# A change to a kernel

A Trainium2 kernel in Tile. Each change is traced through the code before it is run; then its result is given, and at the end why.

## The inputs

From the reference program:

~~~python
D_MODEL = 1024
BATCH = 1
SEQ = 2048
DEPTH = 1
DEC_BATCH = 1
DEC_SEQ = 2048
PAST_LEN = 128
HEAD_DIM = 64
N_HEADS = 8
N_KV_HEADS = 2
Q_PER_KV = N_HEADS // N_KV_HEADS
ATTN_WIDTH = N_HEADS * HEAD_DIM
KV_WIDTH = N_KV_HEADS * HEAD_DIM
N_FGROUPS = 8
FGROUP_DIM = 64
F_WIDTH = N_FGROUPS * FGROUP_DIM
MIX_WIDTH = ATTN_WIDTH + F_WIDTH
IN_WIDTH = ATTN_WIDTH + 2 * KV_WIDTH + ATTN_WIDTH + F_WIDTH + F_WIDTH
PLE_DIM = 256
GRID_W = 64
Q_BLOCK = 128
ROPE_THETA = 10000.0
EPS = 1e-6
kernel_name = "hybrid_gqa_fnet_encoder"
_drawn_inputs = setup_inputs
def setup_inputs(seed: int = 0) -> dict:
    key = jax.random.key(seed)
    ks = jax.random.split(key, 16)
    f32 = jnp.float32
    nrm = lambda k, shape, s: jax.random.normal(k, shape, f32) * s
    return {
        "x_prompt": nrm(ks[0], (BATCH, SEQ, D_MODEL), 1.0),
        "x_sample": nrm(ks[1], (DEC_BATCH, DEC_SEQ, D_MODEL), 1.0),
        "p_prompt": nrm(ks[2], (DEPTH, BATCH, SEQ, PLE_DIM), 1.0),
        "p_sample": nrm(ks[3], (DEPTH, DEC_BATCH, DEC_SEQ, PLE_DIM), 1.0),
        "g_norm": 1.0 + nrm(ks[4], (DEPTH, D_MODEL), 0.02),
        "w_in": nrm(ks[5], (DEPTH, D_MODEL, IN_WIDTH), D_MODEL ** -0.5),
        "g_q": 1.0 + nrm(ks[6], (DEPTH, HEAD_DIM), 0.02),
        "g_k": 1.0 + nrm(ks[7], (DEPTH, HEAD_DIM), 0.02),
        "w_fmix": nrm(ks[8], (DEPTH, N_FGROUPS, FGROUP_DIM, FGROUP_DIM), FGROUP_DIM ** -0.5),
        "w_out": nrm(ks[9], (DEPTH, MIX_WIDTH, D_MODEL), MIX_WIDTH ** -0.5),
        "g_ple": 1.0 + nrm(ks[10], (DEPTH, D_MODEL), 0.02),
        "w_ple_gate": nrm(ks[11], (DEPTH, D_MODEL, D_MODEL), D_MODEL ** -0.5),
        "w_ple": nrm(ks[12], (DEPTH, PLE_DIM, D_MODEL), PLE_DIM ** -0.5),
        "g_final": 1.0 + nrm(ks[13], (D_MODEL,), 0.02),
    }
def setup_inputs(seed=0):
    import zlib
    import numpy as np
    out = dict(_drawn_inputs(seed))
    spreads = {}
    factors = {'g_norm': 7.738,
     'g_q': 8.0,
     'g_k': 8.0,
     'g_ple': 64.0,
     'g_final': 7.503,
     'p_prompt': 2.987,
     'p_sample': 2.979,
     'w_ple_gate': 4.461,
     'w_ple': 2.982}
    for name, (base, spread) in spreads.items():
        noise = np.random.default_rng([zlib.crc32(name.encode()), seed]).standard_normal(out[name].shape)
        drawn = base * np.exp(spread * noise) if base else spread * noise
        out[name] = __import__('jax').numpy.asarray(drawn.astype(out[name].dtype))
    for name, factor in factors.items():
        out[name] = (out[name] * factor).astype(out[name].dtype)
    return out
~~~

## The kernel

This version passes the check below. Parts that the changes do not touch are left out, as marked.

~~~python
import math
from contextlib import ExitStack
import numpy as np
import concourse.bass as bass
import concourse.tile as tile
import concourse.bass_isa as bass_isa
from concourse import mybir
F32 = mybir.dt.float32
F16 = mybir.dt.float16
I32 = mybir.dt.int32
AF = mybir.ActivationFunctionType
ALU = mybir.AluOpType
AX = mybir.AxisListType
PSUM = bass.MemoryType.PSUM
SEQ = 2048
DM = 1024
NT = 16
HD = 64
EPS = 1e-6
U_SC = 2.0 ** 8
W_EXP = 14
QK_EXP = 9
# ... lines 23 to 29 stand in the diff
NW = 14
AH = 2
FP = 2
# ... lines 33 to 35 left out
P32 = 7
WHOLE = 2 * NT - 2
STOPS = (6, 9, 12, 15, 18)
MB = 2
PAD = 6
# ... lines 41 to 47 stand in the diff
    order[8, :64] = 16 * p + 8
    for t in (0, 8):
        order[t, 64:] = (SEQ - order[t, :64]) % SEQ
    order[0, 64] = SEQ // 2
    p = np.arange(128)
    for t in range(1, 8):
# ... lines 54 to 111 stand in the diff
        c_dft1=c1.astype(f),
# ... lines 113 to 118 stand in the diff
    def __init__(self, ctx, tc, a, y):
        self.ctx, self.tc, self.nc = ctx, tc, tc.nc
        self.a, self.y = a, y
# ... lines 122 to 124 left out
        self.st = ep(tc.tile_pool(name="st", bufs=2))
# ... lines 126 to 129 left out
        self.dq, self.d1, self.nflush, self.bg = None, [], 0, iter(())
        self.slow, self.passed, self.step = [], set(), 0
        self.ahead = iter(())
        self.nw2k = 10
        self.sc = {}
        d = lambda n, s, t: nc.dram_tensor(n, s, t, kind="Internal").ap()
# ... lines 136 to 146 stand in the diff
        if self.grouped:
            p, n = (self.psF, "ps_f") if self.psX is None else (self.psG, "ps_g")
        elif self.psX is not None and self.nx % 8 < 5:
            p, n = self.psX, "ps_x"
        else:
            p, n = (self.psF, "ps_f") if self.nx % (8 if self.psX is not None else 3) % 5 == 2 else (self.psG, "ps_g")
        return p.tile([128, 512], F32, name=n)
    def group_bank(self):
        p, n = (self.psX, "ps_x") if self.psX is not None else (self.psG, "ps_g")
        return p.tile([128, 512], F32, name=n)
    def defer(self, fn, first=False):
# ... lines 158 to 161 left out
        def go():
            fn()
            tk[0] = self.nflush
        (self.d1 if first else self.dq).append(go)
        return tk
    def defer_slow(self, fn):
# ... lines 168 to 171 left out
        def go():
            fn()
            tk[0] = self.nflush - 1
# ... lines 175 to 177 left out
        for _ in range(min(n, len(self.slow))):
# ... lines 179 to 189 left out
    def after(self, ticket, more=0):
        while self.dq is not None and (ticket[0] is None or self.nflush <= ticket[0] + more):
            yield None
    def keep(self, name, shape, dt=F32):
        return self.const.tile(shape, dt, name=name, tag=name)
    def rsqrt(self, x, n, u="", e=None, st=None):
        st = st or self.st
        e = e or self.nc.vector
        tl = lambda m: st.tile([128, n], F32, name=f"rs{u}{n}_{m}", tag=f"rs{u}{n}_{m}", bufs=2)
# ... lines 199 to 217 left out
    def pow2(self, name, m, exp):
        nc, st = self.nc, self.st
        mm = st.tile([128, 1], F32, name="p2_mm")
        nc.gpsimd.partition_all_reduce(mm[:], m, 128, bass_isa.ReduceOp.max)
        return self.pow2_all(name, mm, exp)
    def pow2_all(self, name, mm, exp):
# ... lines 224 to 230 left out
        nc.vector.tensor_scalar(out=s[:].bitcast(I32), in0=p[:].bitcast(I32), scalar1=-1,
                                scalar2=(254 + exp) << 23, op0=ALU.mult, op1=ALU.add)
        nc.vector.tensor_scalar(out=i[:], in0=p[:], scalar1=2.0 ** -exp, scalar2=None, op0=ALU.mult)
# ... lines 234 to 236 left out
        self.nc.vector.tensor_scalar(out=t[:], in0=ap, scalar1=f, scalar2=None, op0=ALU.mult)
        return t
    def mul1(self, name, a, b):
# ... lines 240 to 245 stand in the diff
        def load(i):
            if i < 8 * len(blocks):
# ... lines 248 to 253 stand in the diff
        for b, (name, src, cols, g, dest) in enumerate(blocks):
            mx = st.tile([128, 8], F32, name="w_mx")
            for k in range(8):
                nc.vector.tensor_reduce(out=mx[:, k:k + 1], in_=sl[8 * b + k], op=ALU.max, axis=AX.X,
                                        apply_absolute_value=True)
                yield 0.0
            if g is not None:
# ... lines 261 to 265 left out
            mm = st.tile([128, 1], F32, name="p2_mm")
# ... lines 267 to 284 left out
    def weight_far(self, name, src, cols, g, pool):
        nc, st = self.nc, self.st
        sl, ahead, nk = {}, AH, src.shape[0] // 128
        def load(j):
            if j < 2 * nk:
                sl[j] = pool.tile([128, 512], F32, name="w_st", tag="w2k", bufs=self.nw2k)
# ... lines 291 to 301 left out
        mm = st.tile([128, 1], F32, name="p2_mm")
        def scale():
# ... lines 304 to 319 left out
        for _ in range(2):
# ... lines 321 to 334 left out
    def embed_rows(self, pool):
        nc, st = self.nc, self.st
        src = [self.a[n].rearrange("a o (t r) d -> r (a o t) d", t=NT) for n in ("p_prompt", "p_sample")]
        self.ptd = nc.dram_tensor("ptd", (2 * NT, 128, 4, 128), F16, kind="Internal").ap()
        self.pb = self.keep("pb", [128, 2 * NT])
        tl = {}
        def load(i):
            if i < NT:
                tl[i] = pool.tile([128, 2, 256], F32, name="p_in", tag="w2k", bufs=self.nw2k)
# ... lines 344 to 374 left out
    def mm(self, ps, lhs, rhs, n=512, ks=8):
        i = 0
        for k in range(ks):
            for ia, ib in SPLIT3:
                self.nc.tensor.matmul(ps, lhs(ia, k), rhs(ib, k), start=(i == 0), stop=(i == 3 * ks - 1))
                i += 1
            if k + 1 < ks:
# ... lines 382 to 390 stand in the diff
        self.gp = self.keep("gp", [128, 8])
        nc.gpsimd.dma_start(self.gn[:], a["g_norm"].rearrange("o (k p) -> p (o k)", p=128))
# ... lines 393 to 396 left out
        self.gb = {}
        for n in ("g_q", "g_k"):
# ... lines 399 to 405 stand in the diff
        nc, a, st = self.nc, self.a, self.st
        self.gqk = []
        for n in ("g_q", "g_k"):
            gb = self.gb[n]
            m = st.tile([128, 1], F32, name="g_m")
            nc.vector.tensor_reduce(out=m[:], in_=gb[:], op=ALU.max, axis=AX.X, apply_absolute_value=True)
            s, i = self.pow2_all(n, m, QK_EXP)
            self.sc[n] = i
# ... lines 414 to 416 left out
            for d in range(4):
                src = d ^ 1
                nc.vector.tensor_scalar(out=t[:, 64 + 16 * d:80 + 16 * d], in0=gb[:, 16 * src:16 * src + 16],
                                        scalar1=(ns if d % 2 == 0 else s)[:], scalar2=None, op0=ALU.mult)
            self.gqk.append(t)
# ... lines 422 to 440 stand in the diff
        st = self.st
        for n in ("q", "kv"):
            self.inv(n)
        for n in ("q", "kv"):
            t = self.mul1("sq_" + n, self.sc["inv_" + n][:], self.sc["inv_" + n][:])
            self.sc["ms_" + n] = self.scaled("ms_" + n, t[:], 1.0 / HD)
        t = self.mul1("qk_i", self.sc["g_q"][:], self.sc["g_k"][:])
        self.sc["s_scale"] = self.scaled("s_scale", t[:], HD ** -0.5)
        self.sc["s_nscale"] = self.scaled("s_nscale", t[:], -(HD ** -0.5))
    def inv(self, n):
        self.sc["inv_" + n] = self.scaled("inv_" + n, self.sc[n][:], 1.0 / U_SC)
# ... lines 452 to 474 left out
    def project(self, P, PU, W, early, later, wkv, wq, wf, wgf, wga, bg, mid):
        nc, st = self.nc, self.st
        CH, NC = 2, NT // 2
        order = [0] * NC + [1] * NC
        steps = [(s, order[:i].count(s)) for i, s in enumerate(order)]
        n = len(steps)
        v3 = lambda ap: ap.rearrange("p (h d) -> p h d", d=64)
        X, SU, R, HL, U, Z, QN, T1, QS, VL, RT, PQ, PK, KD, KS = ({} for _ in range(15))
        stores, stores_next = [], []
        ok = lambda j: j is not None and 0 <= j < n
        heads = (("q", slice(0, 8), 8, 0), ("kv", slice(8, 10), 2, 1))
# ... lines 486 to 503 left out
        def square_z(i):
            sq = P.tile([128, CH, 10, 64], F32, name="sq", tag="sq", bufs=1)
            nc.scalar.activation(sq[:], Z[i][0][:], AF.Square)
            return sq
        def newton(iq, iu, sq):
            ms = P.tile([128, 11 * CH], F32, name="n_ms", bufs=2)
# ... lines 510 to 542 left out
                U[i] = P.tile([128, CH, 2, 8, 128], F16, name="uc", bufs=3)
# ... lines 544 to 550 left out
        def mm_q(i, tt):
            PQ[i, tt] = self.bank()
            uc = U[i]
            self.drain(self.mm(PQ[i, tt][:], lambda b, k: uc[:, tt, b, k, :], lambda b, k: W["q"][:, b, k, :]))
        def mm_kv(i, tt):
            PK[i, tt] = self.bank()
            uc = U[i]
            self.drain(self.mm(PK[i, tt][:, :256], lambda b, k: uc[:, tt, b, k, :], lambda b, k: W["kv"][:, b, k, :],
                               256))
        def mm_tile(i, tt):
            s, c = steps[i]
            t = c * CH + tt
            if tt == 0:
                Z[i] = (P.tile([128, CH, 10, 64], F32, name="z", bufs=2),
                        P.tile([128, CH, 2, 64], F32, name="vs", bufs=2))
# ... lines 566 to 591 left out
        def rope_q(i):
            qn, t1, rt = QN.pop(i), T1[i], RT.pop(i)
            t2 = P.tile([128, CH, 10, 64], F32, name="t2", bufs=1)
# ... lines 595 to 618 left out
        def lo_q(i):
# ... lines 620 to 638 left out
            stores_next.append(lambda: self.last_stores.dma_start(self.kTd[s][:, :, c].rearrange("v p y r -> p v y r"), kT[:]))
        def sweep_part(us):
            while us > 0 and sweeps:
                try:
                    us -= next(sweeps[0])
                    if done:
                        done.append(True)
                        if len(done) % NBF == 0:
                            next(bg, None)
                        if len(done) % NBF == 2:
                            next(self.ahead, None)
# ... lines 650 to 657 stand in the diff
            hi_u(i)
            for tt in range(CH):
                lo_u(i, tt)
            if iq is not None:
# ... lines 662 to 665 left out
        def iteration(i):
            nonlocal stores, stores_next
            if ok(i + 4):
# ... lines 669 to 677 left out
            sq = square_z(i - 1) if ok(i - 1) else None
            if ok(i - 1) and i > 2:
                VL.pop((i - 1, 1))()
            if ok(i - 3):
                lo_q(i - 3)
            if ok(i - 2):
                rope_q(i - 2)
            rs = None
            if ok(i - 1) or ok(i + 2):
                rs = newton(i - 1 if ok(i - 1) else None, i + 2 if ok(i + 2) else None, sq)
            if ok(i):
                mm_tile(i, 0)
# ... lines 690 to 695 stand in the diff
            if ok(i + 2):
                hi_u(i + 2)
                for tt in range(CH):
                    lo_u(i + 2, tt)
            if ok(i + 4):
                load_x(i + 4, 1)
            if ok(i - 2):
                hi_q(i - 2)
            if ok(i):
                mm_tile(i, 1)
                append(i)
# ... lines 707 to 713 stand in the diff
                self.drain(self.ahead)
                self.last_stores = nc.gpsimd
# ... lines 716 to 719 left out
        def some(g, k):
            for _ in range(k):
# ... lines 722 to 766 left out
        for tt in range(CH):
            VL.pop((1, tt))()
        some(wga, 9)
        append(0)
        sweep_part(10.4)
# ... lines 772 to 774 left out
            f()
        del stores_next[:]
# ... lines 777 to 811 stand in the diff
            yield from self.mm(ps[:], lambda b, k: uc[:, tt, b, k, :], lambda b, k: W["gf"][:, b, k, :])
# ... lines 813 to 819 stand in the diff
        w2k = lambda n, k=512: pool.tile([128, 512], F32, name=n, tag="w2k", bufs=self.nw2k)
        n = CH * 128
        for r in range(4):
            ps = self.bank()
            yield from self.mm(ps[:, :n], lambda b, k: W["ga"][:, b, k, r * 128:(r + 1) * 128],
                               lambda b, k: uc[:, :, b, k, :], n)
            gt = w2k("gat")
            def more(r=r, gt=gt):
                nc.vector.tensor_reduce(out=self.tmax[s][:, c * 4 + r:c * 4 + r + 1], in_=gt[:, :n], op=ALU.max,
                                        axis=AX.X, apply_absolute_value=True)
                nc.gpsimd.dma_start(self.agd[s][1, r * 128:(r + 1) * 128, c * n:(c + 1) * n], gt[:, :n])
            self.silu2(gt[:, :n], ps[:, :n], self.sc["h_ga"], w2k("th"), more)
    def silu2(self, out, z, half, th, then):
        nc = self.nc
        n = out.shape[-1]
        nc.scalar.activation(th[:, :n], z, AF.Tanh, scale=half[:])
        self.defer(lambda: nc.vector.scalar_tensor_tensor(out=out, in0=th[:, :n], scalar=1.0, in1=z,
                                                          op0=ALU.add, op1=ALU.mult), True)
        self.defer(then)
# ... lines 839 to 857 stand in the diff
        def tiles(dma, i, y, dram, sb, load):
# ... lines 859 to 884 stand in the diff
                    todo.pop(0)()
        def mix(t, fT, fx):
# ... lines 887 to 898 stand in the diff
                    yield 0.86
            def both():
                for y in range(2):
                    nc.vector.tensor_tensor(out=fo[y][:], in0=ps[:], in1=fo[1][:],
                                            op=ALU.subtract if y else ALU.add)
                    nc.gpsimd.tensor_tensor(out=fo[y][:], in0=fo[y][:], in1=GF.pop((t, y))[:], op=ALU.mult)
            def fin():
                for y in range(2):
                    c = 2 * (t % 8) + y
                    nc.vector.tensor_reduce(out=self.fmax[t // 8][:, c:c + 1], in_=fo[y][:], op=ALU.max,
                                            axis=AX.X, apply_absolute_value=True)
                    tiles(nc.sync.dma_start, t, y, self.fod, fo[y], False)
            self.defer(both, True)
# ... lines 912 to 955 stand in the diff
    def unit_order(self):
        units = []
        for s in range(2):
            a, b = [[(s, kv, t) for t in range(NT)] for kv in range(2)]
            head, tail = (a[:LAG], []) if s else ([], b[NT - LAG:])
            a, b = a[len(head):], b[:NT - len(tail)]
            mix = sorted([((i + 0.5) / len(a), 0, x) for i, x in enumerate(a)] +
                         [((i + 0.5) / len(b) + 1e-3, 1, x) for i, x in enumerate(b)])
            units += head + [x for _, _, x in mix] + tail
        return units
    def attention(self, kvp):
# ... lines 967 to 969 left out
        last = {units[u][:2]: u for u in range(n)}
        kt, vt, Q, P, O, MX, ACC, AT, M4, S, MR, AR = ({} for _ in range(12))
# ... lines 972 to 984 left out
        def load_q(u):
# ... lines 986 to 988 left out
            src = self.qTd[s][t][:, 4 * kv:4 * kv + 4, :]
# ... lines 990 to 993 left out
        def scores(u, j):
            s, kv, t = units[u]
            P[u, j] = p = pool.tile([128, 2, 512], F32, name="p32", bufs=P32)
            k = kt[s, kv, j // 4]
            todo = [] if j else [(kone, MR.pop(u))]
# ... lines 999 to 1001 left out
            for i, (w, q) in enumerate(todo):
                for e in range(2):
                    sl = slice(64 * e, 64 * e + 64)
# ... lines 1005 to 1022 left out
        def maxima(u, k, first=False):
            s, kv, t = units[u]
            h, half = k // 2, k % 2
# ... lines 1026 to 1030 left out
            for c in range(2):
                sl = slice(64 * c, 64 * c + 64)
# ... lines 1033 to 1070 left out
                AT[u] = at = pool.tile([128, 2, 128], F32, name="at", bufs=2)
# ... lines 1072 to 1090 left out
        self.kvp = kvp
# ... lines 1092 to 1119 left out
        for g in range(8 * n + 7):
# ... lines 1121 to 1131 left out
            self.drain(lead(g))
# ... lines 1133 to 1155 left out
        sc, inv = self.pow2_all(f"mix{s}", b, W_EXP)
# ... lines 1157 to 1163 left out
        ps = self.bank()
        nc.tensor.matmul(ps[0:64, 0:128], m[:], self.ident[:], start=True, stop=True)
        r, mm = [st.tile([128, 4], F32, name=f"mx4{b}", bufs=1) for b in "rs"]
# ... lines 1167 to 1170 left out
        ps = self.bank()
# ... lines 1172 to 1176 left out
    def outp(self, pool0, ow, open_pool):
# ... lines 1178 to 1180 left out
        X, M, PT, HT, IN, TK, TM = ({} for _ in range(7))
        ok = lambda t: 0 <= t < N2
# ... lines 1183 to 1223 left out
        def out3(t, n):
            hT = HT[t]
            def fin(ps):
# ... lines 1227 to 1230 left out
                def products():
                    pp = self.bank()
                    self.drain(self.mm(pp[:], lambda b, k: PT[t][:, 2 * b + k, :], lambda b, k: wp[n][:, b, k, :],
# ... lines 1234 to 1295 left out
                sq = pool.tile([128, DM], F16, name="sq", bufs=1)[:]
# ... lines 1297 to 1386 left out
        first = load(0)
# ... lines 1388 to 1398 left out
        todo, held, started, due, tm, tk, t4 = [], [], [], [], [], {}, {}
# ... lines 1400 to 1422 left out
    def drain(self, g):
        for _ in g:
            pass
    def interleave(self, att, fill, total, steps):
        budget, done, n, live = 0.0, 0.0, float(steps), True
# ... lines 1428 to 1447 left out
    def run(self):
        nc, tc, a = self.nc, self.tc, self.a
        w_in = a["w_in"][0]
# ... lines 1451 to 1453 left out
        with pool("psA", 5, space=PSUM) as self.psX, pool("A", side="right") as A:
            with pool("A1", side="right") as A1:
# ... lines 1456 to 1467 left out
                for n in ("q", "kv"):
                    W[n] = A.tile([128, 2, 8, cols[n][1] - cols[n][0]], F16, name="wr_" + n)
# ... lines 1470 to 1473 left out
                WP = w_stack.enter_context(pool("wts", 3))
# ... lines 1475 to 1488 left out
                def wtile(n):
                    def go():
                        self.WF[n] = WP.tile([128, 2, 8, 512], F16, name="w_" + n, tag="w16")
                        return self.WF[n]
# ... lines 1493 to 1495 left out
                wf = self.weights([block("f", wtile("f"))], stage, 8)
# ... lines 1497 to 1517 left out
        self.att = AP = att_stack.enter_context(pool("att"))
# ... lines 1519 to 1522 left out
        def att():
            yield self.atts.send(AP)
            yield from self.atts
        def fill():
# ... lines 1527 to 1532 stand in the diff
                        w = pool.tile([128, 2, 8, 512], F16, name="w_" + n, tag="w16")
                        ow[n] = [w[:, b] for b in range(2)]
# ... lines 1535 to 1538 left out
                self.WF.clear()
                calls = []
                def hook(n=1):
                    calls.append(n)
                    for _ in range(n if n > 1 else len(calls) % 2):
                        if wl:
                            wl.pop(0)()
                out, go = iter(()), None
                for us in self.fourier2(B, hook):
# ... lines 1548 to 1550 left out
                    go = go or next(out, None)
                    yield us
                hook(16)
            while not go:
                yield None
                go = next(out)
# ... lines 1557 to 1562 left out
        with pool("psD", 5, space=PSUM) as self.psX:
            self.drain(f)
        fill_stack.close()
        w_stack.close()
    def out_consts(self, pool):
        nc, a = self.nc, self.a
        wp = [pool.tile([128, 2, 2, 512], F16, name=f"wp{n}") for n in range(2)]
        gfin = pool.tile([128, DM], F32, name="gfin")
        return (wp, gfin), [lambda n=n: nc.sync.dma_start(wp[n][:], self.wd[f"wp{n}"]) for n in range(2)] + [
# ... lines 1572 to 1578 stand in the diff
def arrange(inputs):
    order = token_order().reshape(-1)
# ... lines 1581 to 1586 stand in the diff
    out = np.empty_like(y)
    out[:, token_order().reshape(-1)] = y
    return out
def kernel(**inputs):
# ... lines 1591 to 1594 left out
    src = arrange(inputs)
    for name, arr in src.items():
# ... lines 1597 to 1603 left out
~~~

## The check

Each version is built for the chip and then run in the instruction-level simulator with its race detector on. The run must end, and the outputs must be finite and agree with the reference within bounds. A version can fail by a data race, a semaphore race, a deadlock, NaN or inf, wrong values, a read of memory that it has not written, or a refusal by the build. The simulator fills memory that was never written with NaN and refuses most reads of bytes that still belong to an earlier tile. Tile gives a tile its slot at its first write; tiles of one tag take their slots in the order in which the code first writes them, while other ready work may be reordered; a deadlock over slots is found when the kernel is built.

## Change 1, to the kernel above

~~~diff
--- before.py
+++ after.py
@@ -23,7 +23,7 @@
 V_SC = 2.0 ** -18
 K_ONE = 2.0 ** 12
 CAP = 5.0
-FILL = 765.0
+FILL = 756.0
 AHEAD = 14
 PVG = 4
 NBF = 5
@@ -41,7 +41,11 @@
 _E = mybir.EngineType
 ALL = {_E.PE, _E.Activation, _E.DVE, _E.Pool, _E.SP}
 SPLIT3 = ((0, 0), (0, 1), (1, 0))
-def token_order():
+EVEN = 8 * 33
+CHB = ((0, 0, range(3)), (0, 99, range(3, 6)), (0, EVEN - 128, range(6, 8)),
+       (1, 0, range(4)), (1, 512 - EVEN - 128, range(4, 8)))
+BLOCKS = (1, 2, 3, 4, 5, 6, 7, 0) + tuple(range(8, 16))
+def base_order():
     p = np.arange(64)
     order = np.zeros((NT, 128), int)
     order[0, :64] = 16 * p
@@ -54,58 +58,80 @@
         order[t] = 16 * (p // 16 + 8 * (p % 16)) + t
         order[t + 8] = SEQ - order[t]
     return order
+def token_order():
+    return base_order().reshape(2, NT // 2, 128).transpose(1, 0, 2).reshape(NT, 128)
 def shape_constants():
     f = np.float32
-    order = token_order()
     inv = (f(10000.0) ** (-np.arange(16, dtype=f) / f(16))).astype(f)
     row = np.repeat(np.arange(32, dtype=f), 64)
     col = np.tile(np.arange(64, dtype=f), 32)
     ar, ac = row[:, None] * inv, col[:, None] * inv
     ang = np.concatenate([ar, ar, ac, ac], -1).astype(np.float64)
     rope = np.concatenate([np.cos(ang), np.sin(ang)], -1).astype(f)
-    rope = rope[order]
-    groups = [[0, 16, 32, 48], [8, 24, 40, 56]]
+    rope = rope[token_order()]
+    order = base_order()
+    groups = [[0, 16, 32, 48, 8, 24, 40, 56]]
     for t in range(1, 8):
-        groups += [[t + 16 * i for i in range(4)], [16 - t + 16 * i for i in range(4)]]
-    c1 = np.zeros((3, 128, 128))
-    for v, t in enumerate((0, 8, 1)):
-        r = (order[t] - t) // 16
-        for g, ms in enumerate(groups):
-            for i, m in enumerate(ms):
-                a = 2 * np.pi * ((r * m) % 128) / 128
-                c1[v, :, 8 * g + 2 * i] = np.cos(a)
-                c1[v, :, 8 * g + 2 * i + 1] = np.cos(np.pi * r) if m == 0 else -np.sin(a)
+        groups.append([t + 16 * i for i in range(4)] + [16 - t + 16 * i for i in range(4)])
+    c1 = np.zeros((6, 128, 128))
+    r = (order[1] - 1) // 16
+    r0, r8 = order[0] // 16, (order[8] - 8) // 16
+    for g, ms in enumerate(groups):
+        for i, m in enumerate(ms):
+            a = 2 * np.pi * ((r * m) % 128) / 128
+            c1[0, :, 16 * g + 2 * i] = np.cos(a)
+            c1[0, :, 16 * g + 2 * i + 1] = np.cos(np.pi * r) if m == 0 else -np.sin(a)
+            a = 2 * np.pi * ((r0 * m) % 128) / 128
+            c1[1, :, 8 * g + i], c1[2, :, 8 * g + i] = np.cos(a), np.sin(a)
+            a = 2 * np.pi * (((2 * r8 + 1) * m) % 256) / 256
+            c1[3, :, 8 * g + i] = np.cos(a)
+            c1[4, :, 8 * g + i] = np.cos(np.pi * r8) if m == 0 else np.sin(a)
+    c1[5, :, 0] = np.cos(np.pi * r0)
     def spectrum(g, tok):
-        re, im = np.zeros(128), np.zeros(128)
+        ev, od = np.zeros((16, 8)), np.zeros((16, 8))
         m = tok % 128
         conj = m > 64
         mm = 128 - m if conj else m
         i, slot = (0, 1) if mm == 64 else (groups[g].index(mm), 0)
-        for t in range(NT):
-            back = t > 8
-            w = np.exp(-2j * np.pi * (((24 - t if back else t) * tok) % SEQ) / SEQ)
-            if back:
-                w = w * np.exp(2j * np.pi * m / 128)
-            re[(2 * i + slot) * 16 + t], im[(2 * i + slot) * 16 + t] = w.real, w.imag
+        sg = -1.0 if conj else 1.0
+        for t in range(1, 8):
+            a = 2 * np.pi * ((t * tok) % SEQ) / SEQ
+            ev[2 * i + slot, t], od[2 * i + slot, t] = np.cos(a), np.sin(a)
             if mm not in (0, 64):
-                w = w * (-1j if conj != back else 1j)
-                re[(2 * i + 1) * 16 + t], im[(2 * i + 1) * 16 + t] = w.real, w.imag
-        return re, im
-    c2 = np.zeros((8, 128, 2, 2, 64))
+                ev[2 * i + 1, t], od[2 * i + 1, t] = sg * np.sin(a), -sg * np.cos(a)
+        alt = (-1.0) ** ((tok + sg * -mm) // 128)
+        if mm != 64:
+            ev[i, 0], ev[8 + i, 0] = 1.0, alt
+            if mm:
+                od[i, 0], od[8 + i, 0] = sg, sg * alt
+        else:
+            od[8, 0] = alt
+        return ev.reshape(-1), -od.reshape(-1)
+    c2 = np.zeros((8, 128, 2, 128))
+    c2x = np.zeros((2, 128, 128))
     for t in range(8):
-        for g in range(2):
-            for j in range(64):
-                tok = order[8 * g, j] if t == 0 else order[t, 64 * g + j]
-                c2[t, :, g, 0, j], c2[t, :, g, 1, j] = spectrum(2 * t + g, tok)
+        for j in range(128):
+            tok = order[t, j] if t else order[8 * (j // 64), j % 64]
+            c2[t, :, 0, j], c2[t, :, 1, j] = spectrum(t, tok)
+            if t == 0 and tok % 128 == 64:
+                c2x[1, 0, j] = 1.0
     a, b = spectrum(0, 0)[0], spectrum(0, SEQ // 2)[0]
-    c2[0, :, 0, 0, 0], c2[0, :, 0, 1, 0] = (a + b) / 2, 0
-    c2x = np.zeros((128, 128))
-    c2x[:, 0] = (a - b) / 2
+    c2[0, :, 0, 0], c2[0, :, 1, 0] = (a + b) / 2, 0
+    c2x[0, :, 0] = (a - b) / 2
+    sc = 1.0 / math.sqrt(2048 * 64)
+    m12, mask = np.zeros((64, 4, 128)), np.zeros((2, 128, 512))
     c = np.arange(64)
-    a = 2 * np.pi * (np.outer(c, c) % 64) / 64
-    sc = 1.0 / math.sqrt(2048 * 64)
-    m12 = np.stack([np.cos(a), np.sin(a)], 1) * sc
-    m12 = np.concatenate([m12, m12], -1)
+    for v, (y, first, heads) in enumerate(CHB[:1] + CHB[2:]):
+        for p in range(128):
+            h, k = divmod(first + p, 31 if y else 33)
+            if h < 8:
+                a = 2 * np.pi * ((c * (k + y)) % 64) / 64
+                m12[:, v, p] = (np.sin(a) if y else np.cos(a)) * sc
+    for y, first, heads in CHB:
+        for p in range(128):
+            h = (first + p) // (31 if y else 33)
+            if h in heads:
+                mask[y, p, 64 * h:64 * h + 64] = 1.0
     ident = np.eye(128)
     return dict(
         c_rope=np.ascontiguousarray(rope),
@@ -113,6 +139,7 @@
         c_dft2=c2.reshape(8, 128, 256).astype(f),
         c_dft2x=c2x.astype(f),
         c_m12=np.ascontiguousarray(m12.astype(f)),
+        c_mask=mask.astype(f),
         c_ident=ident.astype(f),
     )
 class Build:
@@ -136,11 +163,12 @@
         self.qTd = [d(f"qTd{s}", (NT, 128, 8, 128), F16) for s in range(2)]
         self.kTd = [d(f"kTd{s}", (2, 128, NT // 2, 3, 128), F16) for s in range(2)]
         self.vd = [d(f"vd{s}", (2, 128, NT, 64), F32) for s in range(2)]
-        self.gd = [d(f"gd{s}", (128, NT, 512), F32) for s in range(2)]
+        self.gd = [d(f"gd{s}", (128, NT // 2, 512), F32) for s in range(2)]
+        self.gxd = [d(f"gxd{s}", (64, EVEN), F32) for s in range(2)]
         self.gfd = [d(f"gfd{s}", (NT, 128, 512), F32) for s in range(2)]
         self.fod = [d(f"fod{s}", (NT, 128, 512), F32) for s in range(2)]
         self.agd = [d(f"agd{s}", (2, 512, SEQ), F32) for s in range(2)]
-        self.bdd = d("bdd", (128, 2, 4, 128), F32)
+        self.bdd = d("bdd", (128, 2, 512), F32)
         self.wd = {}
     def bank(self):
         self.nx += 1
@@ -240,6 +268,13 @@
         t = self.keep(name, [128, 1])
         self.nc.vector.tensor_tensor(out=t[:], in0=a, in1=b, op=ALU.mult)
         return t
+    def fold_cols(self, w):
+        g = self.nc.gpsimd
+        e = w[:, :EVEN].rearrange("p (h c) -> p h c", c=33)[:, :, 1:32]
+        o = w[:, EVEN:].rearrange("p (h c) -> p h c", c=31)
+        g.tensor_tensor(out=e, in0=e, in1=o, op=ALU.add)
+        g.tensor_scalar(out=o, in0=o, scalar1=-2.0, scalar2=None, op0=ALU.mult)
+        g.tensor_tensor(out=o, in0=o, in1=e, op=ALU.add)
     def weights(self, blocks, stage, ahead):
         nc, st = self.nc, self.st
         sl = {}
@@ -248,6 +283,8 @@
                 _, src, cols, _, _ = blocks[i // 8]
                 sl[i] = stage(i % 8, cols)
                 nc.sync.dma_start(sl[i], src[i % 8 * 128:(i % 8 + 1) * 128, :])
+                if blocks[i // 8][0] == "f":
+                    self.fold_cols(sl[i])
         for i in range(ahead):
             load(i)
             yield "loaded" if i == 7 else 0.0
@@ -382,9 +419,8 @@
                 yield 3 * n / 2400
         yield 3 * n / 2400
     def load_dft1x(self, pool, dma):
-        self.dft1x = pool.tile([128, 2, 128], F32, name="dft1x", bufs=1)
-        for i in range(2):
-            dma(self.dft1x[:, i], self.a["c_dft1"][i])
+        self.dft1x = pool.tile([128, 5, 64], F32, name="dft1x", bufs=1)
+        dma(self.dft1x[:], self.a["c_dft1"][1:6, :, :64].rearrange("v p c -> p v c"))
     def setup(self, tmp):
         nc, a = self.nc, self.a
         self.gn = self.keep("gn", [128, 8])
@@ -399,7 +435,7 @@
             self.gb[n] = tmp.tile([128, 64], F32, name="b_" + n)
             nc.gpsimd.dma_start(self.gb[n][:], a[n].to_broadcast([128, 64]))
         self.dft1 = tmp.tile([128, 128], F32, name="dft1", bufs=1)
-        nc.gpsimd.dma_start(self.dft1[:], a["c_dft1"][2])
+        nc.gpsimd.dma_start(self.dft1[:], a["c_dft1"][0])
         self.ident = self.keep("ident", [128, 128])
         nc.gpsimd.dma_start(self.ident[:], a["c_ident"])
     def setup2(self, tmp):
@@ -422,19 +458,21 @@
     def channel_map(self, pool):
         nc, a = self.nc, self.a
         tl = lambda n, *s: pool.tile(list(s), F32, name=n, tag="w2k", bufs=self.nw2k)
-        m12, wf, bd = tl("m12", 64, 2, 128), tl("wfm", 64, 8, 64), [tl("bd", 128, 4, 128) for _ in range(2)]
+        m12, wf = tl("m12", 64, 4, 128), tl("wfm", 64, 8, 64)
+        bd = [tl("bd", 128, 512) for _ in range(2)]
         nc.sync.dma_start(m12[:], a["c_m12"])
         nc.sync.dma_start(wf[:], a["w_fmix"].rearrange("o g c d -> c (o g) d"))
         for v in range(2):
-            nc.gpsimd.memset(bd[v][:], 0.0)
+            nc.sync.dma_start(bd[v][:], a["c_mask"][v])
         for _ in range(4):
             yield
         for v in range(2):
             ps = self.bank()
-            nc.tensor.matmul(ps[:], m12[:, v, :], wf[:].rearrange("c g d -> c (g d)"), start=True, stop=True)
-            pv = ps[:].rearrange("p (r e d) -> p r e d", e=2, d=64)
-            nc.vector.tensor_copy(bd[v][0:64, :, 0:64], pv[0:64, :, 0, :])
-            nc.vector.tensor_copy(bd[v][64:128, :, 64:128], pv[64:128, :, 1, :])
+            cut = 256 if v else 384
+            for i, sl in enumerate((slice(0, cut), slice(cut, 512))):
+                nc.tensor.matmul(ps[:, sl], m12[:, 2 * v + i, :], wf[:].rearrange("c g d -> c (g d)")[:, sl],
+                                 start=True, stop=True)
+            nc.vector.tensor_tensor(out=bd[v][:], in0=ps[:], in1=bd[v][:], op=ALU.mult)
             yield
             nc.sync.dma_start(self.bdd[:, v], bd[v][:])
     def scales(self):
@@ -650,8 +688,26 @@
                 except StopIteration:
                     del sweeps[0]
         sweeps, done = [], []
+        UF, FT, FS = {}, {}, {}
+        def fold_u(i, h):
+            FT[h] = P.tile([128, CH, 512], F32, name="f_t", tag="t2", bufs=1)
+            x = lambda b: U[i][:, :, b, 4 * h:4 * h + 4, :].rearrange("p t k r -> p t (k r)")
+            nc.gpsimd.tensor_tensor(out=FT[h][:], in0=x(0), in1=x(1), op=ALU.add)
+        def fold_s(i, h):
+            x = FT.pop(h)
+            FS[h] = P.tile([128, 2, 512], F32, name="f_s", tag="sq", bufs=1)
+            for y, op in enumerate((ALU.add, ALU.subtract)):
+                nc.gpsimd.tensor_tensor(out=FS[h][:, y], in0=x[:, 0], in1=x[:, 1], op=op)
+        def fold_hl(i, h):
+            if h == 0:
+                UF[i] = P.tile([128, 2, 2, 8, 128], F16, name="uf", bufs=1)
+            o = lambda b: UF[i][:, :, b, 4 * h:4 * h + 4, :].rearrange("p y k r -> p y (k r)")
+            x = FS.pop(h)
+            nc.scalar.activation(o(0), x[:], AF.Copy)
+            nc.vector.tensor_tensor(out=o(1), in0=x[:], in1=o(0), op=ALU.subtract)
+        folds = lambda i: ok(i) and steps[i][1] > 0
         def append(i):
-            sweeps.append(self.sweep_chunk(*steps[i], U.pop(i), P, self.WF))
+            sweeps.append(self.sweep_chunk(*steps[i], U.pop(i), UF, i, P, self.WF))
         def make_u(i, iq=None):
             sq = square_z(iq) if iq is not None else None
             rs = newton(iq, i, sq)
@@ -690,6 +746,16 @@
             if ok(i):
                 sweep_part(4.0)
                 VL.pop((i, 0))()
+            if folds(i):
+                sweep_part(1.5)
+                fold_u(i, 0)
+                fold_s(i, 0)
+                fold_u(i, 1)
+                sweep_part(8.0)
+                fold_hl(i, 0)
+                fold_s(i, 1)
+                sweep_part(8.0)
+                fold_hl(i, 1)
             sweep_part(1000.0 if i < n else (6.0, 9.0, 5.0, 100.0)[i - n])
             if ok(i - 1):
                 norm_q(i - 1, rs)
@@ -707,7 +773,6 @@
             if i == n - 3:
                 early()
             if i == n:
-                self.drain(bg)
                 later()
             if i == n + 3:
                 self.drain(bg)
@@ -777,35 +842,72 @@
         sq_u(3)
         sweep_part(11.6)
         mid()
+        fold_u(1, 0)
+        fold_s(1, 0)
         make_u(3, 0)
         load_x(5, 1)
+        fold_hl(1, 0)
+        fold_u(1, 1)
+        fold_s(1, 1)
         sq_u(4)
+        sweep_part(6.0)
+        fold_hl(1, 1)
         sweep_part(1000.0)
         append(1)
         done.append(True)
         for i in range(2, n + 4):
             iteration(i)
-    def sweep_chunk(self, s, c, uc, pool, W):
-        yield from self.sweep_f(s, c, uc, pool, W)
+    def sweep_chunk(self, s, c, uc, UF, i, pool, W):
+        yield from self.sweep_f(s, c, uc, UF, i, pool, W)
         yield from self.sweep_ga(s, c, uc, pool, W)
-    def sweep_f(self, s, c, uc, pool, W):
+    def sweep_f(self, s, c, uc, UF, i, pool, W):
         nc = self.nc
         CH = 2
         w2k = lambda n, k=512: pool.tile([128, 512], F32, name=n, tag="w2k", bufs=self.nw2k)
-        F = {}
-        def first(tt):
-            t = c * CH + tt
+        F = []
+        half = (slice(0, EVEN), slice(EVEN, 512))
+        def out(ps):
+            F.append(w2k("ft"))
+            nc.scalar.activation(F[-1][:], ps[:], AF.Copy, scale=self.sc["inv_f"][:])
+        def first():
             pf = self.bank()
-            nc.tensor.matmul(pf[:], self.dft1[:] if t % 8 else self.dft1x[:, t // 8], F.pop(tt)[:], start=True, stop=True)
+            if c:
+                nc.tensor.matmul(pf[:], self.dft1[:], F[0][:], start=True, stop=True)
+            else:
+                for y, sl in enumerate(half):
+                    for t in range(CH):
+                        nc.tensor.matmul(pf[64 * t:64 * t + 64, sl], self.dft1x[:, 2 * t + y], F[t][:, sl],
+                                         start=True, stop=True)
             ge = w2k("ge")
             nc.scalar.activation(ge[:], pf[:], AF.Copy)
-            nc.gpsimd.dma_start(self.gd[s][:, t, :], ge[:])
-            return 0.86
-        for tt in range(CH):
+            if c:
+                nc.gpsimd.dma_start(self.gd[s][:, c, :], ge[:])
+                return 0.86
+            for t in range(CH):
+                nc.gpsimd.dma_start(self.gd[s].rearrange("(g y i) t d -> y g i t d", g=8, y=2)[t, :, :, 0, :],
+                                    ge[64 * t:64 * t + 64])
+            px, gx = self.bank(), w2k("ge")
+            nc.tensor.matmul(px[0:64, :EVEN], self.dft1x[:, 4], F[0][:, :EVEN], start=True, stop=True)
+            nc.scalar.activation(gx[0:64, :EVEN], px[0:64, :EVEN], AF.Copy)
+            nc.gpsimd.dma_start(self.gxd[s], gx[0:64, :EVEN])
+            return 1.3
+        if c:
             ps = self.bank()
-            yield from self.mm(ps[:], lambda b, k: uc[:, tt, b, k, :], lambda b, k: W["f"][:, b, k, :])
-            F[tt] = w2k("ft")
-            nc.scalar.activation(F[tt][:], ps[:], AF.Copy, scale=self.sc["inv_f"][:])
+            uf = UF.pop(i)
+            n = 0
+            for k in range(8):
+                for ia, ib in SPLIT3:
+                    for y, sl in enumerate(half):
+                        nc.tensor.matmul(ps[:, sl], uf[:, y, ia, k, :], W["f"][:, ib, k, sl], start=n == 0,
+                                         stop=n == 23)
+                    n += 1
+                yield 0.64
+            out(ps)
+        else:
+            for tt in range(CH):
+                ps = self.bank()
+                yield from self.mm(ps[:], lambda b, k: uc[:, tt, b, k, :], lambda b, k: W["f"][:, b, k, :])
+                out(ps)
         for tt in range(CH):
             t = c * CH + tt
             ps = self.bank()
@@ -813,7 +915,8 @@
             gt = w2k("gt")
             self.silu2(gt[:], ps[:], self.sc["h_gf"], w2k("th"),
                        lambda t=t, gt=gt: nc.gpsimd.dma_start(self.gfd[s][t], gt[:]))
-            yield first(tt)
+            if tt == 0:
+                yield first()
     def sweep_ga(self, s, c, uc, pool, W):
         nc = self.nc
         CH = 2
@@ -839,19 +942,11 @@
     def fourier_first(self, pool):
         nc = self.nc
         self.F0 = C, G = {}, {}
-        self.cx = pool.tile([128, 128], F32, name="c2x", bufs=1)
-        for t in range(FP):
+        for t in BLOCKS[:FP]:
             C[t] = pool.tile([128, 2, 128], F32, name=f"c2_{t}", bufs=1)
             nc.sync.dma_start(C[t][:].rearrange("p g c -> p (g c)"), self.a["c_dft2"][t])
-            for g in range(2):
-                G[t, g] = (self.kvp.tile([128, 512], F32, name=f"g_in{t}{g}", tag="v1", bufs=2) if t else
-                           pool.tile([128, 512], F32, name=f"g_in{t}{g}", bufs=1))
-                r = 16 * t + 8 * g
-                nc.sync.dma_start(G[t, g][:], self.gd[0][r:r + 8].rearrange("r t d -> (r t) d"))
-            if t == 0:
-                nc.sync.dma_start(self.cx[:], self.a["c_dft2x"])
-        self.bd = pool.tile([128, 2, 4, 128], F32, name="bd", bufs=1)
-        nc.sync.dma_start(self.bd[:], self.bdd)
+            G[t] = self.kvp.tile([128, 512], F32, name=f"g_in{t}", tag="v1", bufs=2)
+            nc.sync.dma_start(G[t][:], self.gd[0][16 * t:16 * t + 16].rearrange("r t d -> (r t) d"))
     def fourier2(self, pool, hook):
         nc = self.nc
         w2k = lambda n: pool.tile([128, 512], F32, name=n, tag="w2k", bufs=self.nw2k)
@@ -859,26 +954,31 @@
             s, t = divmod(i, 8)
             go = lambda d, b: dma(b, d) if load else dma(d, b)
             if t:
-                go(dram[s][t + 8 * y], sb[:])
+                go(dram[s][2 * t + y], sb[:])
             else:
                 for g in range(2):
-                    go(dram[s][8 * g, 64 * y:64 * y + 64], sb[64 * g:64 * g + 64])
-        (C, G), GF, todo = self.F0, {}, []
+                    go(dram[s][g, 64 * y:64 * y + 64], sb[64 * g:64 * g + 64])
+        (C, G), X, GF, todo = self.F0, {}, {}, []
         def load_c(t):
             C[t] = pool.tile([128, 2, 128], F32, name="c2", bufs=FP + 1)
             nc.sync.dma_start(C[t][:].rearrange("p g c -> p (g c)"), self.a["c_dft2"][t % 8])
-        def load_g(t, g):
-            G[t, g] = w2k("g_in")
-            r = 16 * (t % 8) + 8 * g
-            nc.sync.dma_start(G[t, g][:], self.gd[t // 8][r:r + 8].rearrange("r t d -> (r t) d"))
+        def load_g(t):
+            G[t] = w2k("g_in")
+            r = 16 * (t % 8)
+            nc.sync.dma_start(G[t][:], self.gd[t // 8][r:r + 16].rearrange("r t d -> (r t) d"))
+            if t % 8 == 0:
+                X[t] = w2k("g_in")
+                nc.sync.dma_start(X[t][0:64, :EVEN], self.gxd[t // 8])
         def load_gf(t, y):
             GF[t, y] = w2k("gf_in")
             tiles(nc.sync.dma_start, t, y, self.gfd, GF[t, y], True)
         def loads(t):
-            if FP <= t < 16:
-                todo.extend([lambda: load_c(t), lambda: load_g(t, 0), lambda: load_g(t, 1)])
-            if 0 <= t - 1 < 16:
-                todo.extend([lambda: load_gf(t - 1, 0), lambda: load_gf(t - 1, 1)])
+            n, t = t, (BLOCKS + (None,))[min(t, 16)]
+            if FP <= n < 16:
+                todo.extend([lambda: load_c(t), lambda: load_g(t)])
+            if 0 <= n - 1 < 16:
+                p = BLOCKS[n - 1]
+                todo.extend([lambda: load_gf(p, 0), lambda: load_gf(p, 1)])
         def step():
             for _ in range(-(-len(todo) // 4) if len(todo) > 4 else 1):
                 if todo:
@@ -887,12 +987,17 @@
             fo = [w2k("fo") for _ in range(2)]
             for y in (1, 0):
                 ps = self.bank()
-                for r in range(4):
-                    o = ps[:, r * 128:(r + 1) * 128]
-                    x = fx if y else None
-                    nc.tensor.matmul(o, fT[:, r, y, :], self.bd[:, y, r, :], start=True, stop=x is None)
-                    if x is not None:
-                        nc.tensor.matmul(o, x[:, r, :], self.bd[:, 0, r, :], start=False, stop=True)
+                x = fx if y else None
+                for b, (v, _, h) in enumerate(CHB):
+                    if v == y:
+                        sl = slice(64 * h[0], 64 * h[-1] + 64)
+                        nc.tensor.matmul(ps[:, sl], fT[:, b, :], self.bd[:, y, sl], start=True, stop=x is None,
+                                         skip_group_check=True)
+                for b in range(3 if x is not None else 0):
+                    h = CHB[b][2]
+                    sl = slice(64 * h[0], 64 * h[-1] + 64)
+                    nc.tensor.matmul(ps[:, sl], x[:, b, :], self.bd[:, 0, sl], start=False, stop=True,
+                                     skip_group_check=True)
                 if y:
                     nc.scalar.activation(fo[1][:], ps[:], AF.Copy)
                     step()
@@ -912,44 +1017,53 @@
             self.tick = self.defer(lambda: self.defer(lambda: self.defer(lambda: self.defer(fin))))
             step()
             yield 0.86
+        nc.sync.dma_start(self.bd[:], self.bdd)
+        self.cx = pool.tile([128, 2, 128], F32, name="c2x", bufs=1)
+        nc.sync.dma_start(self.cx[:], self.a["c_dft2x"].rearrange("v p c -> p v c"))
         for t in range(FP):
             loads(t)
             while todo:
                 todo.pop(0)()
         prev = iter(())
-        for t in range(16):
-            if t == 10:
+        for n, t in enumerate(BLOCKS):
+            if n == 10:
                 yield from self.after(half, 3)
                 yield "half"
-            loads(t + FP)
-            g, c = [G.pop((t, i)) for i in range(2)], C.pop(t)
-            fT = (pool.tile([128, 4, 2, 128], F32, name="fT", bufs=2) if t >= FP else
-                  self.att.tile([128, 4, 2, 128], F32, name="fT", tag="p32", bufs=P32))
+            loads(n + FP)
+            g, c, gx = G.pop(t), C.pop(t), X.pop(t, None)
+            fT = (pool.tile([128, 5, 128], F32, name="fT", bufs=2) if n >= FP else
+                  self.att.tile([128, 8, 128], F32, name="fT", tag="p32", bufs=P32))
             fx = None
             for i in range(2):
                 ps = self.bank()
-                for r in range(4):
-                    nc.tensor.matmul(ps[:, r * 128:(r + 1) * 128], g[i][:, r * 128:(r + 1) * 128], c[:, i, :],
-                                     start=True, stop=True)
-                nc.scalar.activation(fT[:, :, :, 64 * i:64 * i + 64], ps[:].rearrange("p (r y d) -> p r y d", r=4, y=2),
+                bs = [b for b in range(5) if CHB[b][0] == i]
+                for j, b in enumerate(bs):
+                    o, e = ps[:, j * 128:(j + 1) * 128], EVEN * i + CHB[b][1]
+                    last = gx is None or i > 0
+                    nc.tensor.matmul(o, g[:, e:e + 128], c[:, i, :], start=True, stop=last)
+                    if not last:
+                        nc.tensor.matmul(o, gx[0:64, e:e + 128], self.cx[0:64, 1], start=False, stop=True)
+                nc.scalar.activation(fT[:, bs[0]:bs[-1] + 1, :],
+                                     ps[:, :128 * len(bs)].rearrange("p (r d) -> p r d", d=128),
                                      AF.Copy, scale=self.sc["h_gf"][:])
                 hook()
                 step()
-                yield 0.86
+                yield 0.215 * len(bs)
                 u = next(prev, None)
                 if u is not None:
                     yield u
             if t % 8 == 0:
                 if t:
                     half = self.tick
-                fx = pool.tile([128, 4, 128], F32, name="fx", bufs=1)
+                fx = pool.tile([128, 3, 128], F32, name="fx", bufs=1)
                 ps = self.bank()
-                for r in range(4):
-                    nc.tensor.matmul(ps[:, r * 128:(r + 1) * 128], g[0][:, r * 128:(r + 1) * 128], self.cx[:],
+                for j in range(3):
+                    e = CHB[j][1]
+                    nc.tensor.matmul(ps[:, j * 128:(j + 1) * 128], g[:, e:e + 128], self.cx[:, 0],
                                      start=True, stop=True)
-                nc.scalar.activation(fx[:], ps[:].rearrange("p (r d) -> p r d", r=4), AF.Copy,
+                nc.scalar.activation(fx[:], ps[:, :384].rearrange("p (r d) -> p r d", d=128), AF.Copy,
                                      scale=self.sc["h_gf"][:])
-                yield 0.86
+                yield 0.64
             prev = mix(t, fT, fx)
         yield from prev
         yield from self.after(self.tick, 3)
@@ -1527,6 +1641,7 @@
             self.nw2k = NW
             self.small = C0 = fill_stack.enter_context(pool("C0", side="right"))
             with pool("B", side="right") as B:
+                self.bd = B.tile([128, 2, 512], F32, name="bd")
                 ow = {}
                 def wload(n, k, pool):
                     if k == 0:
@@ -1572,7 +1687,7 @@
             lambda: nc.sync.dma_start(gfin[:], a["g_final"].rearrange("(o d) -> o d", o=1).to_broadcast([128, DM]))]
 _INS = ["x_prompt", "x_sample", "p_prompt", "p_sample", "g_norm", "w_in", "g_q", "g_k", "w_fmix", "w_out",
         "g_ple", "w_ple_gate", "w_ple", "g_final"]
-_CONSTS = ["c_rope", "c_dft1", "c_dft2", "c_dft2x", "c_m12", "c_ident"]
+_CONSTS = ["c_rope", "c_dft1", "c_dft2", "c_dft2x", "c_m12", "c_mask", "c_ident"]
 def build(tc, args, outs):
     with ExitStack() as ctx:
         Build(ctx, tc, args, outs).run()
@@ -1581,6 +1696,9 @@
     src = {n: np.ascontiguousarray(inputs[n]) for n in _INS}
     for n in ("x_prompt", "x_sample", "p_prompt", "p_sample"):
         src[n] = np.ascontiguousarray(src[n][..., order, :])
+    w = src["w_in"][..., 1280:1792].reshape(*src["w_in"].shape[:-1], 8, 64)
+    parts = [w[..., :33].reshape(*w.shape[:-2], EVEN), w[..., :32:-1].reshape(*w.shape[:-2], 512 - EVEN)]
+    src["w_in"] = np.concatenate([src["w_in"][..., :1280], *parts, src["w_in"][..., 1792:]], -1)
     src.update(shape_constants())
     return src
 def restore(y):
~~~

### Trace

1. Hunks in order.
 - FILL becomes 756. New names are EVEN=264, CHB and BLOCKS.
 - `token_order` interleaves t with t+8, the DFT constants are rebuilt, and `c_mask` is new.
 - DRAM `gd` shrinks to [128,8,512], `gxd` is new, and `bdd` becomes [128,2,512].
 - `fold_cols` works in place on the "f" weight stages (gpsimd).
 - `dft1x` becomes [128,5,64].
 - `channel_map` uses masks and two matmuls per bank.
 - `fold_u/fold_s/fold_hl` use tags t2, sq and a new uf (bufs=1).
 - The iteration gains fold calls and loses `self.drain(bg)` at i == n.
 - `sweep_f` runs two column groups per bank.
 - `fourier_first`, `fourier2` and `mix` are rewritten, and `self.bd` moves to pool B.
 - `arrange` permutes `w_in` columns 1280:1792.

2. Weight columns. The widths are 512+256+512=1280, so 1280:1792 is the F input. The even part per group holds channels 0..32 (33×8=264), and the odd part holds 63..33 (31×8=248). `fold_cols` forms e=w1+w63, then o=-2·w63+e=w1−w63. The sums are consistent, and all operands are SBUF on gpsimd, which is legal.

3. Token pairing. Chunk c holds base tiles c and c+8. `fold_u` adds hi and lo for both tiles of four k-blocks, giving [128,2,512]. `fold_s` gives sum and difference, and `fold_hl` splits them to fp16 in `uf[:, y, b, k, :]`. For c=1..7, y=0 pairs with columns 0:264 and y=1 with 264:512. This matches the cosine and sine halves.

4. Can the folds deadlock on tags? f_t is 1024 floats in a 1280-float slot.
 - In an iteration, `fold_s(i,0)` reads f_t before `fold_u(i,1)` writes the next, and `fold_hl(i,0)` precedes `fold_s(i,1)`.
 - At the start, `fold_s(1,0)` writes tag sq, then `make_u(3,0)` writes another sq before `fold_hl(1,0)` reads the first. The second sq waits for that read, but `fold_hl` needs only FS[0] and a fresh uf slot. It is ready work and may go first, so the wait is met.

5. uf, bufs=1. Chunk i−1 is appended at the end of iteration i−1. Iteration i sweeps 4.0+1.5+8.0 µs before `fold_hl(i,0)`, while the chunk's F part is 8×0.64=5.12 µs. The earlier chunks were emptied by the 1000.0 sweep. For i=8, c=0 and no fold is made. Readers of the old uf precede the new write in the code.

6. DRAM `gd`. Rows are 16g+8y+i. Chunk 0 writes rows for y=t at column 0 from ge[64t:64t+64], as [8,8,512] against [64,512]. The element counts agree. Whether the builder accepts the differing split is not in the printed lines. Chunks 1..7 write all 128 rows at column c. Every byte read by `gd[0][16t:16t+16]` is written. `gxd` is written whole by chunk 0 and read into X[t][0:64, :264], and the matmul reads only those partitions and columns.

7. Stage one with c=0. The four matmuls into pf each have start and stop, and none accumulates. Each later start clears bits but not data, as the Trainium skill's PSUM page states, so pf is right. `channel_map` has two complete groups of 256+256 or 384+128 columns, likewise without accumulation.

8. Stage one with c≥1 accumulates in `ps`: `nc.tensor.matmul(ps[:, sl], uf[:, y, ia, k, :], W["f"][:, ib, k, sl], start=n == 0, ...)`. Do the two y groups keep their bits?
 - Trip k=0, n=0, y=0: start=True, columns 0:264 written with hi·hi of k=0, bits set.
 - Same n, y=1: start=True into columns 264:512 of the same 2 KiB bank, all four quadrants. The PSUM page says such a start clears the written bits of the entire bank on those quadrants, keeping the data. The bits of 0:264 are now clear.
 - n=1, y=0: start=False, (ia,ib)=(0,1). The bit is clear, so the product overwrites columns 0:264. The hi·hi product of k=0 is lost.
 - n=1, y=1: the bits of 264:512 are set, so it adds.
 - n=2..23: both halves add, since no further start occurs.
 The even half ends with hi·hi sums of only seven of the eight k-blocks plus small terms.

9. Size of that loss. k=0 carries 128 of 1024 model dimensions, about an eighth of the variance of the projected values. It affects columns 0:264 in chunks 1..7 of both sequences. These feed the cosine half of the Fourier branch of the output. The error is around 35 percent of those values' size, finite, and not rounding.

10. `mix` for t%8==0, y=1. CHB entries 3 and 4 write 0:256 and then 256:512, each start=True. The second start clears the bits of 0:256. Then fx entries write 0:192, 192:384 and 384:512 with start=False. Columns 0:192 and 192:256 are overwritten, while 256:512 add. c2x[0] is nonzero only in token column 0, so fx is zero for other tokens and the odd contribution in 0:256 becomes zero. `skip_group_check=True` silences a check but does not alter the bits. The removed form closed each slice before starting the next, so this fault is new too.

11. `fourier2` first stage. For i=0, j=0..2 the g matmul starts a 128-column slice and the gx matmul follows at once, before the next start. Its bits are still set, so it adds correctly. For i=1 there is one matmul per slice. fT fills entries 0:3 and 3:5, as `mix` reads.

12. Block order. BLOCKS puts 0 at n=7 and 8 at n=8. `loads` maps n to a block, and `half` is set at t=8 before n==10 reads it. G for blocks 1 and 2 comes from `fourier_first`. `self.bd` is loaded in `fourier2` before `mix`, from `bdd`, which `channel_map` writes. The removed `self.drain(bg)` leaves a later drain at n+3, and some of the lines around it are left out.

13. Space. uf adds 8192 bytes per partition in pool P, whose total cannot be formed from what is printed.

14. Weighing. The bit clearing in step 8 is certain on every schedule, because matmuls complete in program order and the second start always follows the first. Step 10 adds a second certain loss. No NaN arises, since the overwritten data are finite. A group check, or the DMA shape in step 6, might object earlier, but no printed line shows either doing so. The forecast is finite wrong values in the Fourier branch.

Verdict before the run: it gives wrong values (chance of passing: 22 in 100).

### Result

The version deadlocked.

~~~text
DeadlockException: Deadlock detected!
Tile sq_971 (needed by I-972, InstActivation from kernel.py::544) is waiting for a slot of tag 'sq' (without tag= or offset=, a tile's tag is its name) of pool 'A1' (bufs=1); all of that tag's slots are held by f_s_968.
If the tiles on a line above must be live at the same time, raise bufs= for their tag or give some of them another tag.
  line 1718, in kernel: with tile.TileContext(nc) as tc:
~~~

## Trying a fix

The message says that sq_971, first written by a ScalarE activation, waits for the one slot of tag 'sq' in pool A1, held by f_s_968. In the start-up code `fold_s(1, 0)` fills f_s, `make_u(3, 0)` calls `square_z(0)`, which writes sq, and the reader `fold_hl(1, 0)` follows only later. Step 4 of the trace counted on that reader being moved ahead. The change's call order set this off. The read must precede the next tile of the tag; moving it keeps bufs=1 and adds no space. `fold_hl(1, 1)` goes ahead of `sq_u(4)` likewise, whose lines are left out; `iteration` already reads first. Steps 8 and 10 name separate faults the deadlock hid: a later start in one bank precedes an earlier group's additions. Both groups are now finished in turn.

~~~diff
--- before.py
+++ after.py
@@ -845,12 +845,12 @@
         fold_u(1, 0)
         fold_s(1, 0)
+        fold_hl(1, 0)
         make_u(3, 0)
         load_x(5, 1)
-        fold_hl(1, 0)
         fold_u(1, 1)
         fold_s(1, 1)
+        fold_hl(1, 1)
         sq_u(4)
         sweep_part(6.0)
-        fold_hl(1, 1)
         sweep_part(1000.0)
         append(1)
@@ -895,12 +895,12 @@
             ps = self.bank()
             uf = UF.pop(i)
-            n = 0
-            for k in range(8):
-                for ia, ib in SPLIT3:
-                    for y, sl in enumerate(half):
+            for y, sl in enumerate(half):
+                n = 0
+                for k in range(8):
+                    for ia, ib in SPLIT3:
                         nc.tensor.matmul(ps[:, sl], uf[:, y, ia, k, :], W["f"][:, ib, k, sl], start=n == 0,
                                          stop=n == 23)
-                    n += 1
-                yield 0.64
+                        n += 1
+                    yield 0.32
             out(ps)
         else:
@@ -994,9 +994,10 @@
                         nc.tensor.matmul(ps[:, sl], fT[:, b, :], self.bd[:, y, sl], start=True, stop=x is None,
                                          skip_group_check=True)
-                for b in range(3 if x is not None else 0):
-                    h = CHB[b][2]
-                    sl = slice(64 * h[0], 64 * h[-1] + 64)
-                    nc.tensor.matmul(ps[:, sl], x[:, b, :], self.bd[:, 0, sl], start=False, stop=True,
-                                     skip_group_check=True)
+                        for j in range(3 if x is not None else 0):
+                            hx = CHB[j][2]
+                            lo, hi = max(sl.start, 64 * hx[0]), min(sl.stop, 64 * hx[-1] + 64)
+                            if lo < hi:
+                                nc.tensor.matmul(ps[:, lo:hi], x[:, j, :], self.bd[:, 0, lo:hi], start=False,
+                                                 stop=True, skip_group_check=True)
                 if y:
                     nc.scalar.activation(fo[1][:], ps[:], AF.Copy)
~~~

Each start-up f_s now has its readers in the code before another sq, so the slot comes free. In both Fourier banks every sum is complete before another start clears the bits. In `mix` the fx product over 192:384 is split at 256, and all 512 columns still receive it once. The risks are another slot wait that this one hid, the removed `self.drain(bg)`, and left-out users of the tags. A pass is somewhat likelier than not. Chance of passing: 66 in 100.

The patched version passed the check.

The pass bears out the three hunks together, off chip; none was run alone, so the accumulation faults rest on the PSUM rule and the need to move `fold_hl(1, 1)` on left-out lines of `sq_u`. The slot fault is cured. Given up are the distance between `fold_s(1, 0)` and its reader, `sweep_part(6.0)` ahead of `fold_hl(1, 1)`, and the alternation of the two column groups.

## Why change 1 failed

With one slot, where the engines keep the written order, as inside `tc.manual_schedule`, the last read of a tile should stand before the code's next write to that tag, because the next tile's first write waits for the slot, and a read standing later on the engine of that write is not moved ahead of it. The message does not state what kept the reads in `fold_hl(1, 0)` from going first. Likely `make_u(3, 0)`, whose Square and `o(0)` both run on ScalarE, held them back. Before the change no fold tile used tag `sq`, so this pair did not exist.

The second rule is that of the Trainium skill's PSUM page: a start clears the written bits of the whole bank on the quadrants written. A group that still has to add must be finished before another matmul there carries a start; or, on disjoint columns, only the first matmul issued there carries one, and the later group's first matmul finds its bits clear and overwrites. The old kernel ran one group per bank in this projection, and in `mix` closed each slice before the next.

On a chip. The build stops while the instructions are being ordered, so no program exists and nothing reaches a chip.

The trace in hindsight. Step 4 went wrong. It found the exact pair, then closed it with "It is ready work and may go first, so the wait is met". That a read may be reordered does not show that it will be. The printed code showed the contrast: in `iteration`, `fold_hl(i, 0)` precedes `fold_s(i, 1)`, and `square_z` stands before the folds. The opening sequence reverses this for f_s and the next sq.

Steps 8 and 10 hold by the PSUM page. The failing version never ran them, since the build ended first. The patched version has neither fault: each column group, with its additions, is complete before the next start in the bank. Step 14 ranked wrong values first, although a build failure comes before any value.

To carry over. When a change puts a new tile on an existing tag, list that tag's writes and last reads in code order, including those inside called helpers. A last read that stands after the write that needs its slot, which with `bufs=1` is the tag's next tile, should not be excused by reordering.
